# A change to a kernel

A Trainium2 kernel in raw Bass. Each change is traced through the code before it is run; then its result is given, and at the end why.

## The inputs

From the reference program:

~~~python
D_MODEL = 1024
BATCH = 1
SEQ = 512
DEPTH = 2
CONV_WIDTH = 3
CONV_CHANNELS = D_MODEL // 2
HGRN_HEAD_DIM = 128
HGRN_HEADS = (D_MODEL // 2) // HGRN_HEAD_DIM
HGRN_WIDTH = HGRN_HEADS * HGRN_HEAD_DIM
HGRN_CHUNK = 64
ATTN_HEAD_DIM = 64
ATTN_HEADS = D_MODEL // ATTN_HEAD_DIM
DILATED_BRANCHES = ((128, 1), (512, 4), (2048, 16))
ATTN_BLOCK = 128
ROPE_THETA = 10000.0
D_FF = -(-8 * D_MODEL // (3 * 256)) * 256
RMS_EPS = 1e-6
N_EVEN = (DEPTH + 1) // 2
N_ODD = DEPTH // 2
REC_IN_WIDTH = 3 * CONV_CHANNELS + 4 * HGRN_WIDTH
kernel_name = "hybrid_conv_hgrn2_dilated_attn_block"
_drawn_inputs = setup_inputs
def setup_inputs(seed: int = 0) -> dict:
    key = jax.random.key(seed)
    ks = jax.random.split(key, 13)
    D = D_MODEL
    f32 = jnp.float32
    def nrm(k, shape, scale):
        return jax.random.normal(k, shape, f32) * scale
    return {
        "x": nrm(ks[0], (BATCH, SEQ, D), 1.0),
        "mix_norm": 1.0 + nrm(ks[1], (DEPTH, D), 0.02),
        "ffn_norm": 1.0 + nrm(ks[2], (DEPTH, D), 0.02),
        "w_in_rec": nrm(ks[3], (N_EVEN, D, REC_IN_WIDTH), D ** -0.5),
        "conv_w": nrm(ks[4], (N_EVEN, CONV_WIDTH, CONV_CHANNELS), CONV_WIDTH ** -0.5),
        "hgrn_lb": nrm(ks[5], (DEPTH + 1, HGRN_WIDTH), 0.5),
        "hgrn_norm": 1.0 + nrm(ks[6], (N_EVEN, HGRN_HEAD_DIM), 0.02),
        "w_out_rec": nrm(ks[7], (N_EVEN, CONV_CHANNELS + HGRN_WIDTH, D), (CONV_CHANNELS + HGRN_WIDTH) ** -0.5),
        "w_qkv_attn": nrm(ks[8], (N_ODD, D, 3 * ATTN_HEADS * ATTN_HEAD_DIM), D ** -0.5),
        "w_o_attn": nrm(ks[9], (N_ODD, ATTN_HEADS * ATTN_HEAD_DIM, D), (ATTN_HEADS * ATTN_HEAD_DIM) ** -0.5),
        "w_ffn_in": nrm(ks[10], (DEPTH, D, 2 * D_FF), D ** -0.5),
        "w_ffn_out": nrm(ks[11], (DEPTH, D_FF, D), D_FF ** -0.5),
        "final_norm": 1.0 + nrm(ks[12], (D,), 0.02),
    }
def setup_inputs(seed=0):
    import zlib
    import numpy as np
    out = dict(_drawn_inputs(seed))
    spreads = {}
    factors = {'ffn_norm': 3.197, 'hgrn_norm': 6.664, 'final_norm': 2.888}
    for name, (base, spread) in spreads.items():
        noise = np.random.default_rng([zlib.crc32(name.encode()), seed]).standard_normal(out[name].shape)
        drawn = base * np.exp(spread * noise) if base else spread * noise
        out[name] = __import__('jax').numpy.asarray(drawn.astype(out[name].dtype))
    for name, factor in factors.items():
        out[name] = (out[name] * factor).astype(out[name].dtype)
    return out
~~~

## The kernel

This version passes the check below. Parts that the changes do not touch are left out, as marked.

~~~python
from contextlib import ExitStack
import numpy as np
import concourse.bass as bass
from concourse import mybir
from concourse.bass import ds
ALU = mybir.AluOpType
ACT = mybir.ActivationFunctionType
F32 = mybir.dt.float32
F32R = mybir.dt.float32r
U8 = mybir.dt.uint8
P = 128
S = 512
D = 1024
KT = D // P
TT = S // P
HG = 4
HEADS, HD = 16, 64
PAIRS = HEADS // 2
FF = 2816
FT = FF // P
EPS = 1e-6
CONV_W = 3
LEVELS = 7
QSCALE = -(HD ** -0.5)
RING, AHEAD = 4, 3
UNIT = 1024
FO_TILES = (6, 6, 5, 5)
assert sum(FO_TILES) == FT
U_REC = 0
U_WOR = U_REC + 28
U_FI = [U_WOR + 8, 0]
U_FO = [U_FI[0] + 2 * FT, 0]
U_QKV = U_FO[0] + 4 * KT
U_WOA = U_QKV + 24
U_FI[1] = U_WOA + 8
U_FO[1] = U_FI[1] + 2 * FT
U_END = U_FO[1] + 4 * KT
assert all(u % RING == 0 for u in (U_WOR, *U_FI, *U_FO, U_QKV, U_WOA, U_END))
E_REC = 0
E_WOR = E_REC + 24
E_FI = [E_WOR + 16, 0]
E_FO = [E_FI[0] + 2 * FT, 0]
E_QKV = E_FO[0] + KT
E_WOA = E_QKV + 2 * PAIRS
E_FI[1] = E_WOA + KT
E_FO[1] = E_FI[1] + 2 * FT
C_MIX, C_FFN, C_FIN, C_CONV, C_LB, C_HN = 0, 16, 32, 40, 52, 64
N_PARAMS = 65
DIAG_STEP = 12
LEVEL_STEP = [13, 13, 14, 14, 15, 15, 16, 17, 18, 19, 20, 21, 22, 23]
TAIL = 24
A_QK = [4, 6, 7, 9, 10, 12, 13, 15]
A_NORM = [6, 7, 9, 10, 12, 13, 15, 17]
A_TR = [7, 9, 10, 12, 13, 15, 16, 18]
A_VP, A_PV = 3, 20
Z_QK = [4 + n for n in range(8)]
Z_NORM = [5 + n for n in range(8)]
Z_TR = [7 + n for n in range(8)]
Z_VP, Z_PV = 3, 16
WOA_BANK = (0, 1, 3)
def unit_cols(u):
    for base in U_FO:
        if base <= u < base + 4 * KT:
            return FO_TILES[u % 4] * P
    return UNIT
class Chain:
    def __init__(self, eng, sem):
        self.eng, self.sem, self.n, self.shift = eng, sem, 0, 0
    def mark(self, ins):
        ins.then_inc(self.sem, 1)
        self.n += 1
    def fence(self):
        self.eng.wait_ge(self.sem, self.shift + self.n)
    def loop(self, i, first, per_round):
        self.shift, self.start, self.per = (i - first) * per_round, self.n, per_round
    def done(self, rounds):
        assert self.n - self.start == self.per, (self.n - self.start, self.per)
        self.shift, self.n = 0, self.start + rounds * self.per
def wait(eng, sem, value):
    if not isinstance(value, int) or value > 0:
        eng.wait_ge(sem, value)
def trunk(nc, x_in, params_in, ident_in, bias_in, masks_in, trig_in, w_rec, w_or, w_fi, w_fo, w_qkv,
          w_oa, out):
    with ExitStack() as ctx:
        def sem(name):
            return ctx.enter_context(nc.semaphore(name))
        base, sbuf_end = {"at": -(-nc.sbuf_base // 32) * 32}, nc.sbuf_top
        ctx.enter_context(nc.sbuf_tensor("arena", [P, (nc.sbuf_top - base["at"]) // 4], F32))
        def sb(name, cols, dt=F32, at=None):
            size = cols * (1 if dt == U8 else 4)
            if at is None:
                at = base["at"]
                base["at"] += -(-size // 32) * 32
            return nc.alloc_sbuf_tensor_at(name, [P, cols], dt, offset=at), at
        x, _ = sb("x", KT * S)
        w_raw, _ = sb("w_raw", RING * UNIT)
        w_hi, _ = sb("w_hi", RING * UNIT, F32R)
        w_lo, _ = sb("w_lo", RING * UNIT, F32R)
        y_hi, at_y = sb("y_hi", KT * S, F32R)
        y_lo, _ = sb("y_lo", KT * S, F32R)
        act_hi, at_b = sb("act_hi", FT * S, F32R)
        act_lo, _ = sb("act_lo", FT * S, F32R)
        rstd, _ = sb("rstd", S)
        sq, _ = sb("sq", S)
        sq_sum, _ = sb("sq_sum", S)
        ident, _ = sb("ident", P)
        ones_d, _ = sb("ones_d", P)
        ones_h, _ = sb("ones_h", P)
        masks, _ = sb("masks", (LEVELS + 1) * P, U8)
        params, _ = sb("params", N_PARAMS)
        lb_e, _ = sb("lb_e", 12)
        lb_s, _ = sb("lb_s", 4)
        lb, _ = sb("lb", 4)
        one_lb, _ = sb("one_lb", 4)
        rstd_tok, _ = sb("rstd_tok", TT)
        neg_max, _ = sb("neg_max", 8)
        denom, _ = sb("denom", 8)
        recip, _ = sb("recip", 8)
        wait_carrier, _ = sb("wait_carrier", 8)
# ... lines 120 to 124 left out
        conv_u, _ = sb("conv_u", S + CONV_W - 1, at=t_slot[0])
        conv_c, _ = sb("conv_c", S, at=t_slot[1])
        conv_y, _ = sb("conv_y", S, at=t_slot[2])
        conv_b, _ = sb("conv_b", S, at=t_slot[3])
        cos_k, _ = sb("cos_k", S, at=t_slot[0])
        sin_k, _ = sb("sin_k", S, at=t_slot[1])
        cos_q, _ = sb("cos_q", S, at=t_slot[2])
        sin_q, _ = sb("sin_q", S, at=t_slot[3])
        bias, _ = sb("bias", S, at=t_slot[4])
        swapped, _ = sb("swapped", S, at=t_slot[5])
# ... lines 135 to 138 left out
        masks_f, _ = sb("masks_f", (LEVELS + 1) * P, at=at_b + 6 * big * 4)
        mix_hi, _ = sb("mix_hi", KT * S, F32R, at=at_b + 7 * big * 4)
        mix_lo, _ = sb("mix_lo", KT * S, F32R, at=at_b + 9 * big * 4)
        state, _ = sb("hg_state", 3 * S, at=at_b + 2 * big * 4)
        khat_t, _ = sb("hg_khat_t", 3 * S, at=at_b + 5 * big * 4)
        ho, ho_sq, ho_rstd = (sb(n, big, at=at_y + m * big * 4)[0] for m, n in enumerate(
            ("hg_o", "hg_o_sq", "hg_o_rstd")))
        o_hi, _ = sb("o_hi", KT * S, F32R, at=at_b)
        o_lo, _ = sb("o_lo", KT * S, F32R, at=at_b + 16384)
        v_tok, _ = sb("v_tok", TT * D, at=at_b + 32768)
        pt = [sb(f"probs_t{e}", TT * S, at=at_b + 49152 + e * 8192)[0] for e in range(2)]
        q_t = [sb(f"q_t{n}", S, at=at_b + 65536 + n * 2048)[0] for n in range(2)]
        k_t = [sb(f"k_t{n}", S, at=at_b + 69632 + n * 2048)[0] for n in range(2)]
        v_pair = [sb(f"v_pair{n}", TT * P, at=at_b + 73728 + n * 2048)[0] for n in range(2)]
        s_sb = [sb(f"scores{n}", S, at=at_b + 77824 + n * 2048)[0] for n in range(2)]
        prob = [sb(f"probs{n}", S, at=at_b + 81920 + n * 2048)[0] for n in range(4)]
        y_fin, _ = sb("y_fin", KT * S, at=at_y)
        G = [ctx.enter_context(nc.psum_tensor(f"gemm{n}", [P, S], F32)) for n in range(4)]
        aux = ctx.enter_context(nc.psum_tensor("aux", [P, 4 * S], F32))
        def A(bank, c0=0, n=S):
            return aux[:, bank * S + c0:bank * S + c0 + n]
# ... lines 160 to 162 left out
        unit_done = sem("unit_done")
        evacuated = sem("evacuated")
# ... lines 165 to 193 left out
        swap_ready = sem("swap_ready")
        vp_ready = sem("vp_ready")
        scored, biased, expd = sem("scored"), sem("biased"), sem("expd")
        normed, turned, pt_ready = sem("normed"), sem("turned"), sem("pt_ready")
        pv_done, oh_ready, o_split = sem("pv_done"), sem("oh_ready"), sem("o_split")
        out_ready, out_stored = sem("out_ready"), sem("out_stored")
        block = ctx.enter_context(nc.Block())
        def wslot(t, u, c0=0, n=None):
            s0 = (u % RING) * UNIT + c0
            return t[:, s0:s0 + (unit_cols(u) if n is None else n)]
        @block.sync
        def _(sp):
            def load(src, unit, slot, cols):
                sp.dma_start(w_raw[:, slot * UNIT:slot * UNIT + cols], src[unit, :, 0:cols]).then_inc(w_loaded[slot], 16)
            def loads(src, base_u, count):
                first = RING if base_u == 0 else 0
                for u in range(first):
                    load(src, u, u % RING, unit_cols(base_u + u))
                with sp.Fori(first // RING, count // RING) as i:
                    for s in range(RING):
                        sp.wait_ge(lo_ready, i * RING + (base_u + s + 1 - RING))
                        cols = unit_cols(base_u + s)
                        sp.dma_start(w_raw[:, s * UNIT:s * UNIT + cols],
                                     src[ds(i * RING + s, 1), :, 0:cols].rearrange("o p c -> (o p) c")
                                     ).then_inc(w_loaded[s], 16)
            loads(w_rec, U_REC, 28)
            loads(w_or, U_WOR, 8)
            loads(w_fi[0], U_FI[0], 2 * FT)
            loads(w_fo[0], U_FO[0], 4 * KT)
            loads(w_qkv, U_QKV, 24)
            loads(w_oa, U_WOA, 8)
            loads(w_fi[1], U_FI[1], 2 * FT)
            loads(w_fo[1], U_FO[1], 4 * KT)
            for n in range(KT):
                sp.wait_ge(out_ready, n + 1)
                sp.dma_start(out[n], y_fin[:, n * S:(n + 1) * S]).then_inc(out_stored, 16)
            sp.wait_ge(out_stored, 16 * KT)
        @block.gpsimd
        def _(pool):
            nc.gpsimd.memset(ones_d[:], 1.0 / D).then_inc(ones_set, 1)
            nc.gpsimd.memset(ones_h[:], 1.0 / P).then_inc(ones_set, 1)
            pool.wait_ge(consts_loaded, 32)
            nc.gpsimd.tensor_copy(masks[:], masks_f[:]).then_inc(masks_ready, 1)
            def add_squares(m, first, n):
                pool.wait_ge(sq_ready, 8 * m + n + 1)
                if first:
                    wait(pool, ms_ready, m)
                    nc.gpsimd.tensor_copy(sq_sum[:], sq[:]).then_inc(sq_added, 1)
                else:
                    pool.wait_ge(sq_added, 8 * m + n)
                    nc.gpsimd.tensor_tensor(sq_sum[:], sq_sum[:], sq[:], ALU.add).then_inc(sq_added, 1)
            for m in range(5):
                add_squares(m, True, 0)
                with pool.Fori(1, KT) as n:
                    add_squares(m, False, n)
        def halves(t, a, L):
            h = 1 << L
            v = t[:, a * 2 * S:(a + 1) * 2 * S].rearrange("p (n two h) -> p n two h", two=2, h=h)
            return v[:, :, 0, :], v[:, :, 1, :]
        def events(step):
            return ([0, 1] if step == DIAG_STEP else []) + [
                2 + e for e in range(2 * LEVELS) if LEVEL_STEP[e] == step]
        ATT = (A_QK, A_NORM, A_TR, A_VP, A_PV)
        LAST_ATT = (Z_QK, Z_NORM, Z_TR, Z_VP, Z_PV)
        @block.scalar
        def _(act):
            def split_hi(u, shift=0):
                s = u % RING
                cols = unit_cols(u)
                act.wait_ge(w_loaded[s], shift * (16 // RING) + 16 * (u // RING + 1))
                wait(act, unit_done, shift + (u + 1 - RING))
                nc.scalar.copy(wslot(w_hi, u, 0, cols), wslot(w_raw, u, 0, cols)).then_inc(hi_ready, 1)
            def norm_tile(m, gain, n, out_t):
                wait(act, sq_added, 8 * m + n)
                xn = x[:, ds(n * S, S)]
                nc.scalar.mul(out_t[:, ds(n * S, S)], xn, params[:, ds(n + gain, 1)]).then_inc(yh_ready, 1)
                nc.scalar.activation(sq[:], xn, ACT.Square).then_inc(sq_ready, 1)
            def rstd_root(m, tok=False):
                act.wait_ge(inv_ready, m + 1)
                if tok:
                    nc.scalar.activation(rstd_tok[:], rstd_tok[:], ACT.Sqrt)
                nc.scalar.activation(rstd[:], rstd[:], ACT.Sqrt).then_inc(rstd_ready, 1)
            def prologue():
# ... lines 277 to 289 left out
                act.wait_ge(lb_shifted, 3)
                nc.scalar.activation(lb_e[:], lb_e[:], ACT.Exp).then_inc(lb_exp, 1)
            def level_exps(e):
                L, a = divmod(e, 2)
                lo, hi = halves(hat, a, L)
                act.wait_ge(diff_ready, e + 1)
                if L:
                    nc.scalar.activation(lo, lo, ACT.Exp)
                nc.scalar.activation(hi, halves(hp, a, L)[1], ACT.Exp).then_inc(exp_ready, 1)
            def conv_hi(j):
                act.wait_ge(conv_ready, j + 1)
                nc.scalar.copy(mix_hi[:, j * S:(j + 1) * S], conv_y[:]).then_inc(mixh_ready, 1)
            def mixer():
                for step in range(0, 36 + 1):
# ... lines 304 to 348 left out
                    if step > U_WOR + 4:
                        for n in (2 * (step - U_WOR - 5), 2 * (step - U_WOR - 5) + 1):
                            act.wait_ge(evacuated, E_WOR + 8 + n + 1)
                            norm_tile(1, C_FFN, n, y_hi)
            def ffn_in(l):
                rstd_root(1 + 2 * l)
                def body(i, last):
                    for s in range(1, 5):
                        u = U_FI[l] + s + AHEAD
                        split_hi(u + 4 * i if last else u, 0 if last else 4 * i)
                        j, k = (s - 1) // 2, FT * l + 2 * i + (s - 1) // 2
                        if s % 2:
                            act.wait_ge(evacuated, E_FI[l] + 4 * i + s)
                            nc.scalar.activation(silu_t[j][:], gate_t[j][:], ACT.Silu).then_inc(silu_ready, 1)
                        else:
                            act.wait_ge(prod_ready, k + 1)
                            nc.scalar.copy(act_hi[:, ds((2 * i + j) * S, S)], up_t[j][:]).then_inc(acth_ready, 1)
                with act.Fori(0, FT // 2 - 1) as i:
                    body(i, False)
                body(FT // 2 - 1, True)
            def ffn_out(l):
                m, gain, out_t = ((2, C_MIX + KT, y_hi), (4, C_FIN, y_fin))[l]
                def body(i, last):
                    for s in range(1, 9):
                        u = U_FO[l] + s + AHEAD
                        if not last:
                            split_hi(u, 8 * i)
                        elif u + 8 * i < U_END:
                            split_hi(u + 8 * i)
                        if s % 4 == 0:
                            n = 2 * i + (s // 4 - 1)
                            act.wait_ge(evacuated, E_FO[l] + n + 1)
                            norm_tile(m, gain, n, out_t)
                with act.Fori(0, KT // 2 - 1) as i:
                    body(i, False)
                body(KT // 2 - 1, True)
            def swap(k, bank):
                act.wait_ge(unit_done, k + (U_QKV + 8 + 1))
                wait(act, evacuated, k + E_QKV)
                for g in range(4):
                    nc.scalar.copy(swapped[32 * (g ^ 1):32 * (g ^ 1) + 32, :], G[bank][32 * g:32 * g + 32, :]
                                   ).then_inc(swap_ready, 1)
            def attend(q, par, pos, tab):
                qk, _, tr, vp, pv = tab
                if pos == vp:
                    wait(act, pv_done, q - 1)
                    src = v_tok[:].rearrange("s (j c) -> s j c", j=TT)[:, :, ds(q * P, P)]
                    nc.scalar.copy(v_pair[par][:].rearrange("s (j c) -> s j c", j=TT), src).then_inc(vp_ready, 1)
                for n in range(8):
                    t = n % 4
                    w = (t + 1) * P
                    if pos == qk[n]:
                        act.wait_ge(biased, 8 * q + n + 1)
                        wait(act, turned, 8 * q + n - 3)
                        nc.scalar.activation(prob[t][:, 0:w], s_sb[n % 2][:, 0:w], ACT.Exp,
                                             bias=neg_max[:, n:n + 1], scale=-1.0,
                                             accum_out=denom[:, n:n + 1]).then_inc(expd, 1)
                    if pos == tr[n]:
                        act.wait_ge(turned, 8 * q + n + 1)
                        if t == 0:
                            wait(act, pv_done, q)
                        dst = pt[n // 4][:].rearrange("s (j t) -> s j t", j=TT)[:, 0:t + 1, t * P:w]
                        nc.scalar.copy(dst, A(2 + n % 2, 0, w).rearrange("s (j t) -> s j t", j=t + 1)
                                       ).then_inc(pt_ready, 1)
                if pos == pv:
                    act.wait_ge(pv_done, q + 1)
                    nc.scalar.copy(o_hi[:, ds(q * S, S)], G[2][:]).then_inc(oh_ready, 1)
            def values(half):
                for t in range(TT):
                    src = A(t) if half == 0 else G[t][:]
                    nc.scalar.activation(v_tok[:, t * D + half * S:t * D + half * S + S], src, ACT.Copy,
                                         scale=rstd_tok[:, t:t + 1]).then_inc(v_ready, 1)
            def pair(p, ps, shift=0):
                for s in range(16):
                    if s % 8 == 0:
                        split_hi(U_QKV + 8 + ps * 2 + s // 8 + AHEAD, shift)
                    if s == 0 and ps == 0:
                        act.wait_ge(unit_done, U_QKV + 8)
                        values(1)
                    if s == 0 and ps > 0:
                        swap(2 * p - 1, 1)
                    if s == 8:
                        swap(2 * p, 0)
                    if ps > 1:
                        attend(p - 2, ps % 2, s + 16, ATT)
                    if ps > 0:
                        attend(p - 1, (ps + 1) % 2, s, ATT)
            def attention():
                act.wait_ge(act_ready, FT)
                act.dma_start(cos_k[:], trig_in[0]).then_inc(trig_loaded, 16)
                act.dma_start(sin_k[:], trig_in[1]).then_inc(trig_loaded, 16)
                act.dma_start(bias[:], bias_in).then_inc(trig_loaded, 16)
                rstd_root(2, tok=True)
                for s in range(1, 8):
                    split_hi(U_QKV + s + AHEAD)
                    if s == 4:
                        act.wait_ge(unit_done, U_QKV + 4)
                        act.wait_ge(rstd_ready, 3)
                        values(0)
                pair(0, 0)
                pair(1, 1)
                with act.Fori(1, PAIRS // 2) as i:
                    for r in range(2):
                        pair(2 * i + r, 2 + r, 4 * (i - 1))
                split_hi(U_WOA + AHEAD)
                swap(2 * PAIRS - 1, 1)
                for s in range(24):
                    attend(PAIRS - 2, 0, s + 16, ATT)
                    attend(PAIRS - 1, 1, s, LAST_ATT)
                for s in range(1, 9):
                    split_hi(U_WOA + s + AHEAD)
                    act.wait_ge(evacuated, E_WOA + s)
                    norm_tile(3, C_FFN + KT, s - 1, y_hi)
            prologue()
# ... lines 463 to 470 left out
        def _(dve):
            V = nc.vector
            chain = Chain(dve, dve_chain)
            def split_lo(u, shift=0):
                cols = unit_cols(u)
                dve.wait_ge(hi_ready, shift + (u + 1))
                V.tensor_tensor(wslot(w_lo, u, 0, cols), wslot(w_raw, u, 0, cols),
                                wslot(w_hi, u, 0, cols).bitcast(F32), ALU.subtract).then_inc(lo_ready, 1)
            def norm_tile(m, gain, n):
                dve.wait_ge(yh_ready, 8 * m + n + 1)
                V.scalar_tensor_tensor(out=y_lo[:, ds(n * S, S)], in0=x[:, ds(n * S, S)],
                                       scalar=params[:, ds(n + gain, 1)],
                                       in1=y_hi[:, ds(n * S, S)].bitcast(F32),
                                       op0=ALU.mult, op1=ALU.subtract).then_inc(y_ready, 1)
            def residual(n, unit, bank):
                dve.wait_ge(unit_done, unit + 1)
                xn = x[:, ds(n * S, S)]
                V.tensor_tensor(xn, xn, bank, ALU.add).then_inc(evacuated, 1)
            def inverse(m, bank, tok_bank=None):
                dve.wait_ge(ms_ready, m + 1)
                if tok_bank is not None:
                    chain.mark(V.tensor_scalar(rstd_tok[:], tok_bank[:, 0:TT], EPS, None, ALU.add))
                    chain.fence()
                    chain.mark(V.reciprocal(rstd_tok[:], rstd_tok[:]))
                chain.mark(V.tensor_scalar(rstd[:], bank, EPS, None, ALU.add))
                chain.fence()
                V.reciprocal(rstd[:], rstd[:]).then_inc(inv_ready, 1)
# ... lines 498 to 524 left out
            def take(u, dst):
                dve.wait_ge(unit_done, u + 1)
                V.tensor_tensor(dst, G[u % 4][:], rstd[:], ALU.mult).then_inc(evacuated, 1)
            def level_diff(e):
                L, a = divmod(e, 2)
                h = 1 << L
                lo = halves(hat, a, L)[0]
                plo = halves(hp, a, L)[0]
                if L:
                    dve.wait_ge(raw_scored, 2 + e - 2 + 1)
                    chain.fence()
                    V.tensor_tensor(lo, plo[:, :, h - 1:h].broadcast_to(plo.shape), plo, ALU.subtract
                                    ).then_inc(diff_ready, 1)
                else:
                    V.tensor_copy(lo, halves(hk, a, L)[0]).then_inc(diff_ready, 1)
            def level_hat(e):
                L, a = divmod(e, 2)
                h = 1 << L
                lo, hi = halves(hat, a, L)
                plo, phi = halves(hp, a, L)
                dve.wait_ge(exp_ready, e + 1)
                if L:
                    V.tensor_tensor(lo, lo, halves(hk, a, L)[0], ALU.mult).then_inc(hat_ready, 1)
                V.tensor_tensor(hi, hi, halves(hq, a, L)[1], ALU.mult).then_inc(hat_ready, 1)
                chain.mark(V.tensor_tensor(phi, phi, plo[:, :, h - 1:h].broadcast_to(phi.shape), ALU.add))
# ... lines 550 to 586 left out
            def mix_split(k, src):
                dve.wait_ge(mixh_ready, k + 1)
                V.tensor_tensor(mix_lo[:, k * S:(k + 1) * S], src, mix_hi[:, k * S:(k + 1) * S].bitcast(F32),
                                ALU.subtract).then_inc(mix_ready, 1)
# ... lines 591 to 687 left out
            def ffn_in(l):
                inverse(1 + 2 * l, A(3))
                dve.wait_ge(rstd_ready, 2 + 2 * l)
                def body(i, last):
                    for s in range(1, 5):
                        u = U_FI[l] + s + AHEAD
                        split_lo(u + 4 * i if last else u, 0 if last else 4 * i)
                        j, k = (s - 1) // 2, FT * l + 2 * i + (s - 1) // 2
                        dve.wait_ge(unit_done, U_FI[l] + 4 * i + s)
                        dst = (gate_t if s % 2 else up_t)[j]
                        V.tensor_tensor(dst[:], G[s - 1][:], rstd[:], ALU.mult).then_inc(evacuated, 1)
                        if s % 2 == 0:
                            dve.wait_ge(evacuated, E_FI[l] + 4 * i + s)
                            dve.wait_ge(silu_ready, k + 1)
                            V.tensor_tensor(dst[:], dst[:], silu_t[j][:], ALU.mult).then_inc(prod_ready, 1)
                            dve.wait_ge(acth_ready, k + 1)
                            tile = ds((2 * i + j) * S, S)
                            V.tensor_tensor(act_lo[:, tile], dst[:], act_hi[:, tile].bitcast(F32), ALU.subtract
                                            ).then_inc(act_ready, 1)
                with dve.Fori(0, FT // 2 - 1) as i:
                    body(i, False)
                body(FT // 2 - 1, True)
            def ffn_out(l):
                def body(i, last):
                    for s in range(1, 9):
                        u = U_FO[l] + s + AHEAD
                        if not last:
                            split_lo(u, 8 * i)
                        elif u + 8 * i < U_END:
                            split_lo(u + 8 * i)
                        if s % 4 == 0:
                            n = 2 * i + (s // 4 - 1)
                            residual(n, U_FO[l] + 8 * i + s - 1, G[s // 4 - 1][:])
                            if l == 0:
                                norm_tile(2, C_MIX + KT, n)
                with dve.Fori(0, KT // 2 - 1) as i:
                    body(i, False)
                body(KT // 2 - 1, True)
            def rope(k, bank, dst, cos, sin, free):
                wait(dve, scored, free)
                dve.wait_ge(swap_ready, 4 * (k + 1))
                chain.mark(V.tensor_tensor(dst[:], G[bank][:], cos[:], ALU.mult))
                chain.mark(V.tensor_tensor(swapped[:], swapped[:], sin[:], ALU.mult))
                chain.fence()
                V.tensor_tensor(dst[:], dst[:], swapped[:], ALU.add).then_inc(evacuated, 1)
            def attend(q, par, pos, tab):
                qk, nrm, _, _, pv = tab
                for n in range(8):
                    t = n % 4
                    w = (t + 1) * P
                    if pos == qk[n]:
                        dve.wait_ge(scored, 8 * q + n + 1)
                        V.memset(wait_carrier[:, n:n + 1], 0.0)
                        V.tensor_tensor_reduce(out=s_sb[n % 2][:, 0:w], in0=A(n % 2, 0, w),
                                               in1=bias[:, (TT - 1 - t) * P:], scale=1.0, scalar=3e38,
                                               op0=ALU.add, op1=ALU.min, accum_out=neg_max[:, n:n + 1]
                                               ).then_inc(biased, 1)
                for n in range(8):
                    t = n % 4
                    w = (t + 1) * P
                    if pos == nrm[n]:
                        dve.wait_ge(expd, 8 * q + n + 1)
                        chain.mark(V.reciprocal(recip[:, n:n + 1], denom[:, n:n + 1]))
                        chain.fence()
                        V.tensor_scalar(prob[t][:, 0:w], prob[t][:, 0:w], recip[:, n:n + 1], None, ALU.mult
                                        ).then_inc(normed, 1)
                if pos == pv:
                    dve.wait_ge(oh_ready, q + 1)
                    V.tensor_tensor(o_lo[:, ds(q * S, S)], G[2][:], o_hi[:, ds(q * S, S)].bitcast(F32),
                                    ALU.subtract).then_inc(o_split, 1)
            def pair(p, ps, shift=0):
                for s in range(16):
                    if s % 8 == 0:
                        split_lo(U_QKV + 8 + ps * 2 + s // 8 + AHEAD, shift)
                    if s == 0 and ps > 0:
                        rope(2 * p - 1, 1, k_t[(ps + 1) % 2], cos_k, sin_k, 8 * (p - 2))
                    if s == 8:
                        rope(2 * p, 0, q_t[ps % 2], cos_q, sin_q, 8 * (p - 1))
                    if ps > 1:
                        attend(p - 2, ps % 2, s + 16, ATT)
                    if ps > 0:
                        attend(p - 1, (ps + 1) % 2, s, ATT)
            def attention():
                inverse(2, G[3][:], G[2])
                for s in range(1, 8):
                    split_lo(U_QKV + s + AHEAD)
                    if s == 3:
                        dve.wait_ge(trig_loaded, 48)
                        dve.wait_ge(rstd_ready, 3)
                        for tab in (cos_k, sin_k):
                            chain.mark(V.tensor_tensor(tab[:], tab[:], rstd[:], ALU.mult))
                        chain.fence()
                        for tab, src in ((cos_q, cos_k), (sin_q, sin_k)):
                            chain.mark(V.tensor_scalar(tab[:], src[:], QSCALE, None, ALU.mult))
                        chain.fence()
                pair(0, 0)
                pair(1, 1)
                with dve.Fori(1, PAIRS // 2) as i:
                    chain.loop(i, 1, 24)
                    for r in range(2):
                        pair(2 * i + r, 2 + r, 4 * (i - 1))
                chain.done(PAIRS // 2 - 1)
                split_lo(U_WOA + AHEAD)
                rope(2 * PAIRS - 1, 1, k_t[1], cos_k, sin_k, 8 * (PAIRS - 2))
                for s in range(24):
                    attend(PAIRS - 2, 0, s + 16, ATT)
                    attend(PAIRS - 1, 1, s, LAST_ATT)
                for s in range(1, 9):
                    split_lo(U_WOA + s + AHEAD)
                    residual(s - 1, U_WOA + s - 1, G[WOA_BANK[(s - 1) % 3]][:])
                    norm_tile(3, C_FFN + KT, s - 1)
            def final_norm():
                inverse(4, A(3))
                dve.wait_ge(rstd_ready, 5)
                dve.wait_ge(yh_ready, 5 * KT)
                for n in range(KT):
                    tile = slice(n * S, (n + 1) * S)
                    V.tensor_tensor(y_fin[:, tile], y_fin[:, tile], rstd[:], ALU.mult).then_inc(out_ready, 1)
            prologue()
            mixer()
# ... lines 808 to 814 left out
        def _(pe):
            def mm3(out, stat, mov, first, last):
                pe.matmul(out, stat[0], mov[0], start=first, stop=False)
                pe.matmul(out, stat[0], mov[1], start=False, stop=False)
                return pe.matmul(out, stat[1], mov[0], start=False, stop=last)
            def weight(u, tile, n=P):
                at = (u % RING) * UNIT + tile * P
                return w_hi[:, at:at + n], w_lo[:, at:at + n]
            def tile_of(hi_t, lo_t, k, c0=0, n=S):
                return hi_t[:, k * S + c0:k * S + c0 + n], lo_t[:, k * S + c0:k * S + c0 + n]
            def begin(u):
                pe.wait_ge(lo_ready, u + 1)
            def y_tile(m, k, first):
                if first:
                    pe.wait_ge(y_ready, 8 * m + k + 1)
                return tile_of(y_hi, y_lo, k)
            def mean_square(m, bank, tok_bank=None):
                if m == 0:
                    pe.wait_ge(ones_set, 2)
                pe.wait_ge(sq_added, 8 * (m + 1))
                if tok_bank is not None:
                    for t in range(TT):
                        pe.matmul(tok_bank[:, t:t + 1], sq_sum[:, t * P:(t + 1) * P], ones_d[:, 0:1],
                                  start=True, stop=True)
                pe.matmul(bank, ones_d[:], sq_sum[:], start=True, stop=True).then_inc(ms_ready, 1)
            def whole_tile(u, bank, m, first):
                for k in range(KT):
                    ins = mm3(bank, weight(u, k), y_tile(m, k, first), k == 0, k == KT - 1)
                ins.then_inc(unit_done, 1)
# ... lines 844 to 856 left out
            MS_BANKS = {0: (G[3][:], G[2]), 2: (G[3][:], G[2])}
            def score_event(ev):
# ... lines 859 to 866 left out
                else:
                    L = (ev - 2) // 2
# ... lines 869 to 909 left out
            def mixer():
# ... lines 911 to 920 left out
                for u in range(U_WOR, U_WOR + 8):
                    begin(u)
                    half = (u - U_WOR) // 4
                    for e in range(2):
                        n = 2 * (u - U_WOR) + e
                        pe.wait_ge(evacuated, E_WOR + n - 4 + 1)
                        for k in range(4):
                            pe.wait_ge(mix_ready, 4 * half + k + 1)
                            ins = mm3(G[n % 4][:], weight(u, 4 * e + k), tile_of(mix_hi, mix_lo, 4 * half + k),
                                      k == 0, k == 3)
                    ins.then_inc(unit_done, 1)
                    tail(u)
            def ffn_in(l, bank_free):
                m = 1 + 2 * l
                def body(i, first):
                    for s in range(4):
                        begin(U_FI[l] + 4 * i + s)
                        pe.wait_ge(evacuated, bank_free[s] if first else E_FI[l] + 4 * i + s - 3)
                        whole_tile(U_FI[l] + s, G[s][:], m, first and s == 0)
                        if first and s == 0:
                            mean_square(m, A(3))
                body(0, True)
                with pe.Fori(1, FT // 2) as i:
                    body(i, False)
            def ffn_out(l):
                def body(i, first):
                    for e in range(2):
                        pe.wait_ge(evacuated, E_FO[l] if first else E_FO[l] + 2 * i + e - 1)
                        k = 0
                        for s in range(4):
                            begin(U_FO[l] + 8 * i + 4 * e + s)
                            for tile in range(FO_TILES[s]):
                                if first and e == 0:
                                    pe.wait_ge(act_ready, FT * l + k + 1)
                                ins = mm3(G[e][:], weight(U_FO[l] + s, tile), tile_of(act_hi, act_lo, k),
                                          k == 0, k == FT - 1)
                                k += 1
                            ins.then_inc(unit_done, 1)
                body(0, True)
                with pe.Fori(1, KT // 2) as i:
                    body(i, False)
            def attend(q, par, pos, tab):
                qk, _, tr, _, pv = tab
                for n in range(8):
                    e, t = divmod(n, 4)
                    if pos == qk[n]:
                        pe.wait_ge(evacuated, 2 * q + (E_QKV + 2))
                        wait(pe, biased, 8 * q + n - 1)
                        rows = slice(e * HD, (e + 1) * HD)
                        pe.matmul(A(n % 2, 0, (t + 1) * P), q_t[par][rows, t * P:(t + 1) * P],
                                  k_t[par][rows, 0:(t + 1) * P], start=True, stop=True).then_inc(scored, 1)
                    if pos == tr[n]:
                        pe.wait_ge(normed, 8 * q + n + 1)
                        wait(pe, pt_ready, 8 * q + n - 1)
                        for j in range(t + 1):
                            ins = pe.transpose(A(2 + n % 2, j * P, P), prob[t][:, j * P:(j + 1) * P], ident[:])
                        ins.then_inc(turned, 1)
                if pos == pv:
                    pe.wait_ge(pt_ready, 8 * q + 8)
                    pe.wait_ge(vp_ready, q + 1)
                    wait(pe, o_split, q)
                    for j in range(TT):
                        for e in range(2):
                            ins = pe.matmul(G[2][e * HD:(e + 1) * HD, j * P:],
                                            v_pair[par][:, j * P + e * HD:j * P + (e + 1) * HD],
                                            pt[e][:, j * S + j * P:(j + 1) * S], start=j == 0, stop=j == TT - 1,
                                            skip_group_check=True)
                    ins.then_inc(pv_done, 1)
            def pair(p, ps):
                for s in range(16):
                    k, j = s % 8, s // 8
                    if k == 0:
                        begin(U_QKV + 8 + 2 * p + j)
                        if ps == 0:
                            pe.wait_ge(v_ready, 2 * TT + j + 1)
                        else:
                            pe.wait_ge(evacuated, E_QKV + 2 * p - 1 + j)
                    ins = mm3(G[j][:], weight(U_QKV + 8 + 2 * ps + j, k), tile_of(y_hi, y_lo, k), k == 0, k == KT - 1)
                    if k == KT - 1:
                        ins.then_inc(unit_done, 1)
                    if s == 0 and ps == 1:
                        pe.wait_ge(v_ready, 3 * TT)
                    if ps > 1:
                        attend(p - 2, ps % 2, s + 16, ATT)
                    if ps > 0:
                        attend(p - 1, (ps + 1) % 2, s, ATT)
            def attention():
                token_major(U_QKV, A, 2, True)
                pe.wait_ge(evacuated, E_QKV)
                pe.wait_ge(inv_ready, 3)
                token_major(U_QKV + 4, lambda t: G[t][:], 2, False)
                pair(0, 0)
                pair(1, 1)
                with pe.Fori(1, PAIRS // 2) as i:
                    for r in range(2):
                        pair(2 * i + r, 2 + r)
                s = 0
                for n in range(3):
                    begin(U_WOA + n)
                pe.wait_ge(evacuated, E_QKV + 2 * PAIRS - 1)
                for k in range(KT):
                    pe.wait_ge(o_split, k + 1)
                    for n in range(3):
                        if k == 0 and n == 1:
                            pe.wait_ge(evacuated, E_QKV + 2 * PAIRS)
                        ins = mm3(G[WOA_BANK[n]][:], weight(U_WOA + n, k), tile_of(o_hi, o_lo, k), k == 0, k == KT - 1)
                        if k == KT - 1:
                            ins.then_inc(unit_done, 1)
                        attend(PAIRS - 2, 0, s + 16, ATT)
                        attend(PAIRS - 1, 1, s, LAST_ATT)
                        s += 1
                for n in range(3, KT):
                    begin(U_WOA + n)
                    pe.wait_ge(evacuated, E_WOA + n - 2)
                    for k in range(KT):
                        ins = mm3(G[WOA_BANK[n % 3]][:], weight(U_WOA + n, k), tile_of(o_hi, o_lo, k), k == 0, k == KT - 1)
                    ins.then_inc(unit_done, 1)
            mixer()
            ffn_in(0, [E_FI[0] - 3 + b for b in range(4)])
            ffn_out(0)
            attention()
            pe.wait_ge(o_split, PAIRS)
            ffn_in(1, [E_FI[1] - 1, E_FI[1], E_FI[1], E_FI[1]])
            ffn_out(1)
            mean_square(4, A(3))
def blocks(w):
    k, n = w.shape
    return w.reshape(k // P, P, n // P, P).transpose(2, 1, 0, 3).reshape(n // P, P, k)
def token_major_units(w):
    k, n = w.shape
    return (w.reshape(k // (2 * P), 2, P, n // S, S).transpose(3, 0, 2, 1, 4)
            .reshape(n // S * (k // (2 * P)), P, 2 * S))
def constants():
    tq, ks = np.arange(P)[:, None], np.arange(P)[None, :]
    bias = np.empty((P, TT, P), np.float32)
# ... lines 1056 to 1070 left out
def kernel(x, mix_norm, ffn_norm, w_in_rec, conv_w, hgrn_lb, hgrn_norm, w_out_rec, w_qkv_attn, w_o_attn,
# ... lines 1072 to 1078 left out
    bias, masks, trig = constants()
# ... lines 1080 to 1107 left out
    t = {name: nc.dram_tensor(name, a.shape, mybir.dt.from_np(a.dtype), kind="ExternalInput").ap()
         for name, a in arrays.items()}
    out = nc.dram_tensor("out", (KT, P, S), F32, kind="ExternalOutput").ap()
# ... lines 1111 to 1115 left out
~~~

## The check

Each version is built for the chip and then run in the instruction-level simulator with its race detector on. The run must end, and the outputs must be finite and agree with the reference within bounds. A version can fail by a data race, a semaphore race, a deadlock, NaN or inf, wrong values, a read of memory that it has not written, or a refusal by the build. The simulator fills memory that was never written with NaN and refuses most reads of bytes that still belong to an earlier tile.

## Change 1, to the kernel above

~~~diff
--- before.py
+++ after.py
@@ -49,14 +49,18 @@
 DIAG_STEP = 12
 LEVEL_STEP = [13, 13, 14, 14, 15, 15, 16, 17, 18, 19, 20, 21, 22, 23]
 TAIL = 24
-A_QK = [4, 6, 7, 9, 10, 12, 13, 15]
-A_NORM = [6, 7, 9, 10, 12, 13, 15, 17]
-A_TR = [7, 9, 10, 12, 13, 15, 16, 18]
-A_VP, A_PV = 3, 20
-Z_QK = [4 + n for n in range(8)]
-Z_NORM = [5 + n for n in range(8)]
-Z_TR = [7 + n for n in range(8)]
-Z_VP, Z_PV = 3, 16
+class Positions:
+    def __init__(self, qk, bias, exp, norm, turn, probs, pv):
+        self.qk = qk
+        self.bias = [q + bias for q in qk]
+        self.exp = [q + exp for q in qk]
+        self.norm = [q + norm for q in qk]
+        self.turn = [q + turn for q in qk]
+        self.probs = [q + probs for q in qk]
+        self.values, self.pv, self.out = 3, pv, pv + 1
+ATT = Positions([6, 8, 9, 11, 12, 14, 15, 17], 1, 2, 4, 5, 6, 25)
+LAST_ATT = Positions([6 + n for n in range(8)], 1, 2, 3, 4, 5, 19)
+SWAP, ROPE = 0, 4
 WOA_BANK = (0, 1, 3)
 def unit_cols(u):
     for base in U_FO:
@@ -253,8 +257,6 @@
         def events(step):
             return ([0, 1] if step == DIAG_STEP else []) + [
                 2 + e for e in range(2 * LEVELS) if LEVEL_STEP[e] == step]
-        ATT = (A_QK, A_NORM, A_TR, A_VP, A_PV)
-        LAST_ATT = (Z_QK, Z_NORM, Z_TR, Z_VP, Z_PV)
         @block.scalar
         def _(act):
             def split_hi(u, shift=0):
@@ -382,35 +384,37 @@
                 with act.Fori(0, KT // 2 - 1) as i:
                     body(i, False)
                 body(KT // 2 - 1, True)
-            def swap(k, bank):
-                act.wait_ge(unit_done, k + (U_QKV + 8 + 1))
-                wait(act, evacuated, k + E_QKV)
-                for g in range(4):
-                    nc.scalar.copy(swapped[32 * (g ^ 1):32 * (g ^ 1) + 32, :], G[bank][32 * g:32 * g + 32, :]
-                                   ).then_inc(swap_ready, 1)
+            def swap(k, bank, g):
+                if g == 0:
+                    act.wait_ge(unit_done, k + (U_QKV + 8 + 1))
+                    wait(act, evacuated, k + E_QKV)
+                nc.scalar.copy(swapped[32 * (g ^ 1):32 * (g ^ 1) + 32, :], G[bank][32 * g:32 * g + 32, :]
+                               ).then_inc(swap_ready, 1)
             def attend(q, par, pos, tab):
-                qk, _, tr, vp, pv = tab
-                if pos == vp:
+                if pos == tab.values:
                     wait(act, pv_done, q - 1)
                     src = v_tok[:].rearrange("s (j c) -> s j c", j=TT)[:, :, ds(q * P, P)]
                     nc.scalar.copy(v_pair[par][:].rearrange("s (j c) -> s j c", j=TT), src).then_inc(vp_ready, 1)
                 for n in range(8):
                     t = n % 4
                     w = (t + 1) * P
-                    if pos == qk[n]:
-                        act.wait_ge(biased, 8 * q + n + 1)
-                        wait(act, turned, 8 * q + n - 3)
-                        nc.scalar.activation(prob[t][:, 0:w], s_sb[n % 2][:, 0:w], ACT.Exp,
-                                             bias=neg_max[:, n:n + 1], scale=-1.0,
-                                             accum_out=denom[:, n:n + 1]).then_inc(expd, 1)
-                    if pos == tr[n]:
+                    if pos == tab.probs[n]:
                         act.wait_ge(turned, 8 * q + n + 1)
                         if t == 0:
                             wait(act, pv_done, q)
                         dst = pt[n // 4][:].rearrange("s (j t) -> s j t", j=TT)[:, 0:t + 1, t * P:w]
                         nc.scalar.copy(dst, A(2 + n % 2, 0, w).rearrange("s (j t) -> s j t", j=t + 1)
                                        ).then_inc(pt_ready, 1)
-                if pos == pv:
+                for n in range(8):
+                    t = n % 4
+                    w = (t + 1) * P
+                    if pos == tab.exp[n]:
+                        act.wait_ge(biased, 8 * q + n + 1)
+                        wait(act, turned, 8 * q + n - 3)
+                        nc.scalar.activation(prob[t][:, 0:w], s_sb[n % 2][:, 0:w], ACT.Exp,
+                                             bias=neg_max[:, n:n + 1], scale=-1.0,
+                                             accum_out=denom[:, n:n + 1]).then_inc(expd, 1)
+                if pos == tab.out:
                     act.wait_ge(pv_done, q + 1)
                     nc.scalar.copy(o_hi[:, ds(q * S, S)], G[2][:]).then_inc(oh_ready, 1)
             def values(half):
@@ -425,10 +429,10 @@
                     if s == 0 and ps == 0:
                         act.wait_ge(unit_done, U_QKV + 8)
                         values(1)
-                    if s == 0 and ps > 0:
-                        swap(2 * p - 1, 1)
-                    if s == 8:
-                        swap(2 * p, 0)
+                    if SWAP <= s < SWAP + 4 and ps > 0:
+                        swap(2 * p - 1, 1, s - SWAP)
+                    if 8 + SWAP <= s < 8 + SWAP + 4:
+                        swap(2 * p, 0, s - 8 - SWAP)
                     if ps > 1:
                         attend(p - 2, ps % 2, s + 16, ATT)
                     if ps > 0:
@@ -451,8 +455,9 @@
                     for r in range(2):
                         pair(2 * i + r, 2 + r, 4 * (i - 1))
                 split_hi(U_WOA + AHEAD)
-                swap(2 * PAIRS - 1, 1)
                 for s in range(24):
+                    if SWAP <= s < SWAP + 4:
+                        swap(2 * PAIRS - 1, 1, s - SWAP)
                     attend(PAIRS - 2, 0, s + 16, ATT)
                     attend(PAIRS - 1, 1, s, LAST_ATT)
                 for s in range(1, 9):
@@ -731,27 +736,26 @@
                 chain.fence()
                 V.tensor_tensor(dst[:], dst[:], swapped[:], ALU.add).then_inc(evacuated, 1)
             def attend(q, par, pos, tab):
-                qk, nrm, _, _, pv = tab
                 for n in range(8):
                     t = n % 4
                     w = (t + 1) * P
-                    if pos == qk[n]:
+                    if pos == tab.norm[n]:
+                        dve.wait_ge(expd, 8 * q + n + 1)
+                        chain.mark(V.reciprocal(recip[:, n:n + 1], denom[:, n:n + 1]))
+                        chain.fence()
+                        V.tensor_scalar(prob[t][:, 0:w], prob[t][:, 0:w], recip[:, n:n + 1], None, ALU.mult
+                                        ).then_inc(normed, 1)
+                for n in range(8):
+                    t = n % 4
+                    w = (t + 1) * P
+                    if pos == tab.bias[n]:
                         dve.wait_ge(scored, 8 * q + n + 1)
                         V.memset(wait_carrier[:, n:n + 1], 0.0)
                         V.tensor_tensor_reduce(out=s_sb[n % 2][:, 0:w], in0=A(n % 2, 0, w),
                                                in1=bias[:, (TT - 1 - t) * P:], scale=1.0, scalar=3e38,
                                                op0=ALU.add, op1=ALU.min, accum_out=neg_max[:, n:n + 1]
                                                ).then_inc(biased, 1)
-                for n in range(8):
-                    t = n % 4
-                    w = (t + 1) * P
-                    if pos == nrm[n]:
-                        dve.wait_ge(expd, 8 * q + n + 1)
-                        chain.mark(V.reciprocal(recip[:, n:n + 1], denom[:, n:n + 1]))
-                        chain.fence()
-                        V.tensor_scalar(prob[t][:, 0:w], prob[t][:, 0:w], recip[:, n:n + 1], None, ALU.mult
-                                        ).then_inc(normed, 1)
-                if pos == pv:
+                if pos == tab.out:
                     dve.wait_ge(oh_ready, q + 1)
                     V.tensor_tensor(o_lo[:, ds(q * S, S)], G[2][:], o_hi[:, ds(q * S, S)].bitcast(F32),
                                     ALU.subtract).then_inc(o_split, 1)
@@ -759,9 +763,9 @@
                 for s in range(16):
                     if s % 8 == 0:
                         split_lo(U_QKV + 8 + ps * 2 + s // 8 + AHEAD, shift)
-                    if s == 0 and ps > 0:
+                    if s == ROPE and ps > 0:
                         rope(2 * p - 1, 1, k_t[(ps + 1) % 2], cos_k, sin_k, 8 * (p - 2))
-                    if s == 8:
+                    if s == 8 + ROPE:
                         rope(2 * p, 0, q_t[ps % 2], cos_q, sin_q, 8 * (p - 1))
                     if ps > 1:
                         attend(p - 2, ps % 2, s + 16, ATT)
@@ -788,8 +792,9 @@
                         pair(2 * i + r, 2 + r, 4 * (i - 1))
                 chain.done(PAIRS // 2 - 1)
                 split_lo(U_WOA + AHEAD)
-                rope(2 * PAIRS - 1, 1, k_t[1], cos_k, sin_k, 8 * (PAIRS - 2))
                 for s in range(24):
+                    if s == ROPE:
+                        rope(2 * PAIRS - 1, 1, k_t[1], cos_k, sin_k, 8 * (PAIRS - 2))
                     attend(PAIRS - 2, 0, s + 16, ATT)
                     attend(PAIRS - 1, 1, s, LAST_ATT)
                 for s in range(1, 9):
@@ -960,22 +965,21 @@
                 with pe.Fori(1, KT // 2) as i:
                     body(i, False)
             def attend(q, par, pos, tab):
-                qk, _, tr, _, pv = tab
                 for n in range(8):
                     e, t = divmod(n, 4)
-                    if pos == qk[n]:
+                    if pos == tab.qk[n]:
                         pe.wait_ge(evacuated, 2 * q + (E_QKV + 2))
                         wait(pe, biased, 8 * q + n - 1)
                         rows = slice(e * HD, (e + 1) * HD)
                         pe.matmul(A(n % 2, 0, (t + 1) * P), q_t[par][rows, t * P:(t + 1) * P],
                                   k_t[par][rows, 0:(t + 1) * P], start=True, stop=True).then_inc(scored, 1)
-                    if pos == tr[n]:
+                    if pos == tab.turn[n]:
                         pe.wait_ge(normed, 8 * q + n + 1)
                         wait(pe, pt_ready, 8 * q + n - 1)
                         for j in range(t + 1):
                             ins = pe.transpose(A(2 + n % 2, j * P, P), prob[t][:, j * P:(j + 1) * P], ident[:])
                         ins.then_inc(turned, 1)
-                if pos == pv:
+                if pos == tab.pv:
                     pe.wait_ge(pt_ready, 8 * q + 8)
                     pe.wait_ge(vp_ready, q + 1)
                     wait(pe, o_split, q)
~~~

### Trace

1. The diff, hunk by hunk.
 - Constants: the A_/Z_ lists become `Positions`, with separate steps for qk, bias, exp, norm, turn, probs, pv and out; `SWAP, ROPE = 0, 4`.
 - The `ATT`/`LAST_ATT` tuples inside the block are removed.
 - ScalarE `swap` takes `g`, one 32-partition copy per call, touching `swapped`, G[0]/G[1] and `swap_ready`.
 - ScalarE `attend`: the probs copy is looped before exp, and `o_hi` moves to `tab.out`.
 - ScalarE `pair` calls `swap` over s = 0..3 and 8..11, and the tail over s = 0..3.
 - VectorE `attend`: norm is looped before bias, and `o_lo` moves to `tab.out`.
 - VectorE `pair` calls rope at s = 4 and 12; in the tail the rope moves from before the loop to s = 4.
 - PE `attend`: names only, with new positions. The PE's `pair` and `attention` are unchanged.

2. Positions by hand. ATT: qk 6,8,9,11,12,14,15,17; bias 7,9,10,12,13,15,16,18; exp 8,10,11,13,14,16,17,19; norm 10,12,13,15,16,18,19,21; turn 11,13,14,16,17,19,20,22; probs 12,14,15,17,18,20,21,23; pv 25, out 26. All lie below 32, so `s` and `s + 16` reach each one once. LAST_ATT: qk 6..13, bias 7..14, exp 8..15, norm 9..16, turn 10..17, probs 11..18, pv 19, out 20, all inside `range(24)`. No event is dropped.

3. Does bias n+2 overwrite `s_sb[n % 2]` before exp n has read it? Bias carries no wait on `expd`; only norm does. ATT: norm 0 and bias 2 both stand at 10, norm 1 and bias 3 at 12, norm 2 and bias 4 at 13, norm 5 and bias 7 at 18. The norm loop now comes first, so `dve.wait_ge(expd, 8 * q + n + 1)` precedes the write. LAST_ATT: norm n at 9+n, bias n+2 at 9+n, the same. From one q to the next, norm 7 at 21 (s=5) precedes the next bias 0 at s=7. That wait orders each overwrite, `neg_max` columns included.

4. `prob[t]`, `denom` and `pt`. Exp n waits `turned` for n-4: exp 4 at 14, turn 0 at 11. `denom[n]` is rewritten only after the next q's `biased`, and VectorE issues that after `chain.fence()` has waited for the old reciprocal. `pt` is guarded by `wait(act, pv_done, q)` at t == 0: probs 0 at s=12, the previous pv at s=9. No access escapes here.

5. PSUM banks. Scores use aux 0/1 under `wait(pe, biased, 8 * q + n - 1)`; transposes use aux 2/3 under `pt_ready`; pv into G[2] waits `o_split`. VectorE's read of G[2] follows `oh_ready`, so it cannot meet ScalarE's read in that bank, a pairing that the Trainium skill's PSUM page lists as a collision. All of these waits survive.

6. Split swap. Only g == 0 waits; g = 1..3 follow on the same queue. Swap 2p at s = 8..11 needs rope 2p-1, at VectorE's s = 4. Rope waits `swap_ready >= 4 * (k + 1)`, all four pieces. Each piece crosses quadrants with 32 rows, as before. The chain count per round is 2 pairs × (2 ropes × 2 + 8 norms) = 24, matching `chain.loop(i, 1, 24)`.

7. Steady-state progress, pair p. At s = 8 the PE waits `evacuated >= E_QKV + 2 * p`, which is rope 2p-1, at VectorE's s = 4. Before that rope VectorE needs q=p-2's bias 7 (position 18, s=2), scored by the PE at position 17, s=1. The PE reaches s=1 well before its wait at s=8. Scores of q=p-1 at s=6 wait for `2 * q + (E_QKV + 2)`, the same rope. Norms up to position 19 need exps up to 17 (s=1), whose transposes are also early. The loop advances.

8. The tail, where the PE interleaves WOA instead of projection. Can the PE still reach what VectorE needs before the moved rope? Take PE s by s (s = 3k + n).
 - Before the loop: `pe.wait_ge(evacuated, E_QKV + 2 * PAIRS - 1)` = E_QKV+15, met by rope 14 at VectorE's s = 12 of pair 7.
 - s=0 (k=0, n=0): matmul into G[0], then `attend(6, 0, 16)`: turn[3] = 16.
 - s=1 (k=0, n=1): `pe.wait_ge(evacuated, E_QKV + 2 * PAIRS)` = E_QKV+16, which needs rope 15. Only after it come the mm3 and `attend(6, 0, 17)`, whose qk[7] = 17 issues the last score of q=6, raising `scored` to 8·6+8 = 56.

9. VectorE in the same tail.
 - s=0: position 16 gives norm 4 and bias 6; score 6 (qk 15) was issued at pair 7's s=15.
 - s=1: position 17 has neither a norm nor a bias.
 - s=2: position 18 gives norm 5, then bias 7: `dve.wait_ge(scored, 8 * q + n + 1)` = 56.
 - s=4: `if s == ROPE: rope(2 * PAIRS - 1, ...)`, the instruction that raises `evacuated` to E_QKV+16.
 So VectorE stands at s=2 for score 56, which the PE issues at s=1 after its wait; and the PE stands at s=1 for rope 15, which VectorE issues at s=4.

10. Can another increment meet the PE's wait? In attention `evacuated` is raised by rope (16 in all) and by `residual` of WOA, which comes after the tail loop on VectorE. E_WOA = E_QKV + 2·PAIRS confirms that the ropes alone make up the sixteen. Can score 56 come earlier? `scored` is raised only in the PE's `attend`, one per score in order, and position 17 of q=6 occurs only at tail s=1. Could the PE pass its wait? It is an in-order queue, and the wait precedes position 17 in program order. ScalarE cannot help: its swaps at s = 0..3 only feed the rope.

11. Was the cycle open before? The removed line put `rope(2 * PAIRS - 1, ...)` ahead of the tail loop, with a `scored` bound of 8·6 = 48, and q=6's last score sat at position 15, inside pair 7. Both changes, the later rope and qk[7] = 17, are needed to close the cycle, and both are made.

12. Weighing. The buffers and banks keep their ordering, and the steady loop advances. The tail has a two-engine cycle that does not depend on timing: the PE at tail s=1 on `evacuated`, VectorE at tail s=2 on `scored`. Everything before it should run cleanly, so the forecast is a run that stops in the attention tail with engines waiting for ever.

Verdict before the run: it deadlocks (chance of passing: 3 in 100).

### Result

The version deadlocked.

~~~text
DeadlockException: Deadlock detected!
simulate(): machine quiescent with 16 timeline(s) still parked — deadlock:
  Core 0: DVE waits for PE, PE waits for DVE.
  The program has branches, so an instruction said to be still to come may never run.
  Core 0: DVE is stuck at I-2883 (Memset, kernel.py:753): scored (Sem162) is 55 and must be >= 56. PE I-5731 (Matmult, kernel.py:974) would add 1, but comes 6 instructions after I-5723, where PE is stuck; 8 more instructions would add to it.
  Core 0: PE is stuck at I-5723 (Matmult, kernel.py:822): evacuated (Sem107) is 107 and mus
~~~

## Trying a fix

Steps 8 and 9 found it. DVE's Memset lacks score 56 (`scored` 55); PE's Matmult is parked with `evacuated` at 107, its bound cut off but by code E_QKV + 16 = 108. Both `attend` calls must precede that wait, since turn 4 also feeds ScalarE's remaining swap pieces.

~~~diff
--- before.py
+++ after.py
@@ -1026,4 +1026,7 @@
                     pe.wait_ge(o_split, k + 1)
                     for n in range(3):
+                        attend(PAIRS - 2, 0, s + 16, ATT)
+                        attend(PAIRS - 1, 1, s, LAST_ATT)
+                        s += 1
                         if k == 0 and n == 1:
                             pe.wait_ge(evacuated, E_QKV + 2 * PAIRS)
@@ -1031,7 +1034,4 @@
                         if k == KT - 1:
                             ins.then_inc(unit_done, 1)
-                        attend(PAIRS - 2, 0, s + 16, ATT)
-                        attend(PAIRS - 1, 1, s, LAST_ATT)
-                        s += 1
                 for n in range(3, KT):
                     begin(U_WOA + n)
~~~

Score 7 and turn 4 of q=6 now precede the wait. ScalarE can finish probs 4 and its fourth swap piece, and VectorE can pass bias 7 and norm 6 to rope 15. G[1] keeps its guard, no count changes, and the final output event at position 20 still precedes k=7. The remaining risk is a race after the tail that the deadlock hid; the later waits appear intact. Chance of passing: 92 in 100.

The patched version passed the check.

The run confirms that the tail ends with no race reported; the patched version was not run on a chip. The patch cures the fault. "Both `attend` calls must precede" overstates: the `LAST_ATT` call issues nothing on the PE before s=6. "Remaining swap pieces" is one piece, g=3. All 24 slots now queue their projection matmul behind that slot's attention waits, though the fault concerned only s=1.

## Why change 1 failed

The deciding rule comes from the code: an engine's wait holds back everything later in its queue, so an event that the awaited increment needs may not stand behind that wait, directly or through a third engine. Before the change, all four swap pieces and rope 15 stood ahead of the tail loop. On a chip the same waits would park the engines: the Trainium skill's page on debugging hangs names unsatisfiable semaphore waits as a cause (not run).

The trace in hindsight. Steps 8 and 9 decided it, and both hold. Step 10 closes ScalarE with "its swaps at s = 0..3 only feed the rope" and so misses that probs[4], at position 18, parks ScalarE at s=2 before piece g=3. Step 11's need for both changes therefore holds for the cycle it names, not for this second one, which would remain with only the rope placed back before the loop. Step 11 is right about the old code. The failing run did not settle steps 3 to 5 on races; the patched version keeps those positions and passed.

To carry over. When events of a software pipeline are moved to other steps, rerun the prologue, the steady loop and the epilogue per engine: for each wait there, check that its producer does not sit behind a wait on the consumer's own later step, through third engines too.
